# A change to a kernel

A Trainium2 kernel in raw Bass. Each change is traced through the code before it is run; then its result is given, and at the end why.

## The inputs

From the reference program:

~~~python
D_MODEL = 1024
BATCH = 1
SEQ = 512
DEPTH = 2
N_MIXERS = 2
SSM_GROUP = 16
SSM_GROUPS = D_MODEL // SSM_GROUP
SSM_STATE = 64
CONV_WIDTH = 3
FFN_HIDDEN = ((8 * D_MODEL + 3 * 256 - 1) // (3 * 256)) * 256
N_SSM_LAYERS = (DEPTH + 1) // 2
N_CONV_LAYERS = DEPTH // 2
RMS_EPS = 1e-6
DT_MIN = 1e-3
DT_MAX = 1e-1
N_ATTN_LAYERS = (DEPTH + 1) // 2
N_HGRN_LAYERS = DEPTH // 2
ATTN_HEAD_DIM = 64
ATTN_HEADS = D_MODEL // ATTN_HEAD_DIM
DILATED_PATTERNS = ((128, 1), (512, 4), (2048, 16))
N_GROUPS = len(DILATED_PATTERNS)
ROPE_THETA = 10000.0
HGRN_EXPAND = 128
HGRN_HEADS = D_MODEL // HGRN_EXPAND
HGRN_DK = HGRN_EXPAND
HGRN_DV = D_MODEL // HGRN_HEADS
HGRN_CHUNK = 64
D_FF = 4 * D_MODEL
LN_EPS = 1e-5
DEEPNORM_ALPHA = (2 * DEPTH) ** 0.25
DEEPNORM_BETA = (8 * DEPTH) ** -0.25
F32 = jnp.float32
_drawn_inputs = setup_inputs
def setup_inputs(seed=0):
    out = dict(first_inputs(seed))
    for name, value in second_inputs(seed + 1).items():
        if name != "x":
            out[name + "_2"] = value
    return out
def setup_inputs(seed=0):
    import zlib
    import numpy as np
    out = dict(_drawn_inputs(seed))
    spreads = {}
    factors = {'norm1_g': 4.498,
     'norm2_g': 6.319,
     'b_ada': 2.91,
     'ssm_a_re': 64.0,
     'ssm_a_im': 47.384,
     'ssm_log_step': 55.64,
     'ssm_b_re': 64.0,
     'ssm_b_im': 64.0,
     'ssm_c_re': 64.0,
     'ssm_c_im': 64.0,
     'final_g': 2.819,
     'hgrn_norm_g_2': 24.077,
     'lb_logits_2': 8.0}
    for name, (base, spread) in spreads.items():
        noise = np.random.default_rng([zlib.crc32(name.encode()), seed]).standard_normal(out[name].shape)
        drawn = base * np.exp(spread * noise) if base else spread * noise
        out[name] = __import__('jax').numpy.asarray(drawn.astype(out[name].dtype))
    for name, factor in factors.items():
        out[name] = (out[name] * factor).astype(out[name].dtype)
    return out
~~~

## The kernel

This version passes the check below. Parts that the changes do not touch are left out, as marked.

~~~python
import itertools
import math
from contextlib import ExitStack
import numpy as np
from concourse import mybir
from concourse.alu_op_type import AluOpType as ALU
F32 = mybir.dt.float32
F32R = mybir.dt.float32r
BF16 = mybir.dt.bfloat16
I32 = mybir.dt.int32
ACT = mybir.ActivationFunctionType
AX = mybir.AxisListType
# ... lines 13 to 15 left out
KT = D // P
HALF = 4 * 512
# ... lines 18 to 34 left out
P_FFN_B = P_CONVO + 2
P_ATTN = P_FFN_B + 17
P_ATTNO = P_ATTN + 24
# ... lines 38 to 53 left out
LAST = {1: P_FFN_A - 1, 2: P_CONV - 1, 3: P_FFN_B - 1, 4: P_ATTN - 1, 5: P_FFN_C - 1, 6: P_HGRN - 1, 7: P_FFN_D - 1, 8: N_PAIRS - 1}
# ... lines 55 to 61 left out
    before = 0 if n == 1 else 10 + 12 * (n - 2)
# ... lines 63 to 67 left out
    before = 0 if n == 1 else 7 + 9 * (n - 2)
# ... lines 69 to 75 left out
def half_width(p):
    if P_CONV <= p < P_CONVO:
        return (4 * 384, 4 * 384)
    if P_ATTN <= p < P_ATTNO:
        return (4 * 384, 4 * 384)
    if P_HGRN <= p < P_HGRNO:
        return (2048, 2048) if p in (P_HGRN, P_HGRNO - 1) else (1024, 1024)
    if p in (P_FFN_A + 15, P_FFN_A + 16, P_FFN_B + 15, P_FFN_B + 16):
        return (2048, 1024)
    return (2048, 2048)
def build(nc, xT, xU, cT, cC, adap, adaw, bada, norms, s5a, s5bc, s5d, wstream, convw, lnp, hgn, lbl,
          rot, masks, hmask, consts, jsel, gsel, out):
    with ExitStack() as ctx:
        masks = masks.bitcast(BF16)
        def sem(name):
            return ctx.enter_context(nc.semaphore(name))
# ... lines 92 to 111 left out
        raw = sb("raw", [P, 2, HALF])
# ... lines 113 to 135 left out
        ct = sb("ct", [P, 2 * T], c=s5)
        GS = sb("GS", [P, P + 8], c=s5)
        ABg = sb("ABg", [P, 8, 16], c=s5)
        JS = sb("JS", [1, 8, P], c=s5)
        prm = sb("prm", [P, 24, 32], c=s5)
        AP_ = sb("AP_", [P, 2, 9, 32], c=s5)
        QP = sb("QP", [P, 2, 8, 32], c=s5)
        AB_f = sb("AB_f", [P, 2, KT], c=s5)
        FT = sb("FT", [P, 2, 4, P], c=s5)
        Kf = sb("Kf", [P, 8, 64], c=s5)
        u_s = sb("u_s", [P, 2, T], c=s5)
        U_s = sb("U_s", [P, 2, 8, NC_S5], c=s5)
        rt = sb("rt", [P, 2, 4 * NC_S5], c=s5)
        Xin = sb("Xin", [P, 2, 4, NC_S5 + 1], c=s5)
        Yi = sb("Yi", [P, 8, 4, 16], c=s5)
        yv = sb("yv", [P, T], c=s5)
        s5.close()
        Hh = sb("Hh", [P, KT, T], F32R)
        Hl = sb("Hl", [P, KT, T], F32R)
        ws = ExitStack()
        Wh = sb("Wh", [P, 2, 2 * HALF], F32R, c=ws)
        Wl = sb("Wl", [P, 2, 2 * HALF], F32R, c=ws)
        ws.close()
        WhA, WlA, QKb = [], [], []
        for w, name in ((WhA, "WhA"), (WlA, "WlA")):
            for s in range(2):
                w.append(sb(name + str(s), [P, 8 * 384], F32R))
                QKb.append(sb(name + "_QK" + str(s), [P, 2, T]))
        tmp = sb("tmp", [P, 4, T])
        nv = sb("nv", [P, 3, T])
        mu = sb("mu", [P, T])
        SQA = nv[:, 1, :]
        at = ExitStack()
        ROT = tmp[:, 2:4, :]
        MK = sb("MK", [P, 4, 512], BF16, c=at)
        QK = sb("QK", [P, 6, T], c=at)
        V0 = sb("V0", [P, 6, P], c=at)
        V12 = sb("V12", [P, 4, 2 * P], c=at)
        QKT = ([QKb[x // 2][:, x % 2, :] for x in range(6)], [QK[:, x, :] for x in range(6)])
        swp = (mu, Rn)
        Pr = (nv[:, 0, :], nv[:, 1, :])
        PT = (nv[:, 2, :], sq[:, 0, :])
        V0T = sq[:, 1, :]
        sm = sb("sm", [P, 2, 4], c=at)
        at.close()
        hg = ExitStack()
        HM = sb("HM", [P, 4, P], c=hg)
        RST = sb("RST", [P, T], c=hg)
        HQ, HKD, HKE, HS0, HS1 = (sb(n, [P, T], c=hg) for n in ("HQ", "HKD", "HKE", "HS0", "HS1"))
        Hq = (HQ, sq[:, 1, :])
        Hkd = (HKD, tmp[:, 1, :])
        Hke = (HKE, tmp[:, 2, :])
        Hf = (HS1, nv[:, 0, :])
        Hb = (HS0, tmp[:, 0, :])
        Heb = (tmp[:, 3, :], nv[:, 2, :])
        Hemb = (mu, nv[:, 1, :])
        HkT = (HS0, mu)
        Ham = (HS1, tmp[:, 0, :])
        Hv = (nv[:, 0, :], nv[:, 2, :])
        Hln = (nv[:, 1, :], HS0)
        Hr = (Rn, HS1)
        Hon = tmp[:, 3, :]
        HV = sb("HV", [P, 4, 256], c=hg)
        SS = sb("SS", [P, 7, P], c=hg)
        hg.close()
        cv = ExitStack()
        CVb = sb("CVb", [P, 2 + T], c=cv)
        adab = sb("adab", [P, 2, HALF], c=cv)
        c_act2 = sb("c_act2", [P, D], c=cv)
        bada2 = sb("bada2", [P, 80], c=cv)
        cv.close()
        consts_in = sem("consts_in")
        s5a_in, bc_in, c_in, cst_in = sem("s5a_in"), sem("bc_in"), sem("c_in"), sem("cst_in")
        land_in = [sem("land_in" + str(i)) for i in range(4)]
        ada_pe, rho_done = sem("ada_pe"), sem("rho_done")
        x_in = sem("x_in")
        xu_in, xu2_in = sem("xu_in"), sem("xu2_in")
        late_in = sem("late_in")
        raw_in = [sem("raw_in0"), sem("raw_in1")]
        ada2_in = [sem("ada2_in0"), sem("ada2_in1")]
        ada2_used, c2_in, c2_act = sem("ada2_used"), sem("c2_in"), sem("c2_act")
        split_h = sem("split_h")
        split_l = sem("split_l")
        acc_ready = sem("acc_ready")
        free_act = sem("free_act")
        free_dve = sem("free_dve")
        out_done = sem("out_done")
        v_ord = sem("v_ord")
        a_ord = sem("a_ord")
        nm_x = sem("nm_x")
        nm_sq = sem("nm_sq")
        nm_sa = sem("nm_sa")
        nm_mm = sem("nm_mm")
        nm_xs = sem("nm_xs")
        nm_mean = sem("nm_mean")
        nm_v = sem("nm_v")
        nm_r0 = sem("nm_r0")
        nm_t = sem("nm_t")
        nm_h = sem("nm_h")
        nm_l = sem("nm_l")
        nm_xb = sem("nm_xb")
        nm_m2, nm_ctr, nm_y = sem("nm_m2"), sem("nm_ctr"), sem("nm_y")
        acc_half = sem("acc_half")
        class Order:
            def __init__(self, eng, s):
                self.eng, self.s, self.n = eng, s, 0
            def step(self, ins):
                ins.then_inc(self.s, 1)
                self.n += 1
            def sync(self):
                self.eng.wait_ge(self.s, self.n)
            def link(self, ins):
                self.step(ins)
                self.sync()
        s5_s = {n: sem("s5_" + n) for n in (
            "fir", "mods", "cact", "ab", "sel", "rn", "ru", "abu", "tab", "e", "f", "tr", "ftc", "kx", "kf", "inc",
            "xin", "inter", "yi", "y", "gh", "gl", "xr", "us", "xu", "u", "f1", "row", "col", "rnp", "bb", "nc", "prm_a", "prm_v", "rot1")}
        lb_diff, lb_done = sem("lb_diff"), sem("lb_done")
        hid_t = sem("hid_t")
        hid_f = sem("hid_f")
        hid_h = sem("hid_h")
        hid_l = sem("hid_l")
        at_s = {n: sem("at_" + n) for n in (
            "swap",
            "qf",
            "swf",
            "qk",
            "v0t",
            "v0x",
            "v0",
            "v",
            "s",
            "max",
            "p",
            "pn",
            "pt",
            "ptc",
            "o",
            "otl")}
        def by_block(a, f):
            return a[:, 256 * f:256 * f + 256].rearrange("p (b r n) -> p r b n", b=4, r=2)
        def by_class2(a, f):
            return a[:, 256 * f:256 * f + 256].rearrange("p (r b n) -> p r b n", r=2, b=4)
        def w_part(w, wa, p, h, n):
            if P_ATTN <= p < P_ATTNO:
                return wa[p % 2][:, h * n:(h + 1) * n]
            return w[:, p % 2, h * HALF:h * HALF + n]
        def w_high(p, h, n):
            return w_part(Wh, WhA, p, h, n)
        def w_low(p, h, n):
            return w_part(Wl, WlA, p, h, n)
        def attn_bank(un, i):
            return (11 * un + i) % 4
        hg_s = {n: sem("hg_" + n) for n in (
            "sf",
            "f",
            "k1",
            "ln",
            "b",
            "bd",
            "ex",
            "sg",
            "qd",
            "ke",
            "kd",
            "v",
# ... lines 302 to 338 left out
        def _(sp):
# ... lines 340 to 343 left out
            for a in range(2):
                sp.dma_start(raw[:, a, :], adap[a]).then_inc(raw_in[a], 16)
# ... lines 346 to 351 left out
            for a in range(6, N_ADA_PE):
                sp.wait_ge(ada_pe, a - 5)
                sp.dma_start(raw[:, a % 2, :], adap[a]).then_inc(raw_in[a % 2], 16)
# ... lines 355 to 358 left out
            def load(p, widths):
                for h in range(2):
                    if isinstance(p, int) and p == 0:
                        sp.wait_ge(ada_pe, N_ADA_PE - 1 + h)
                    else:
                        sp.wait_ge(split_l, 2 * p - 1 + h)
                    sp.dma_start(raw[:, h, 0:widths[h]], wstream[p][:, h * HALF:h * HALF + widths[h]]).then_inc(raw_in[h], 16)
            def load_run(first, end):
                with sp.Fori(0, end - first) as i:
                    load(first + i, half_width(first))
            def load_swiglu(first):
                load_run(first, first + 15)
                load(first + 15, half_width(first + 15))
                load(first + 16, half_width(first + 16))
            load(0, half_width(0))
# ... lines 374 to 378 left out
            load(P_ATTN, half_width(P_ATTN))
            load(P_ATTN + 1, half_width(P_ATTN + 1))
# ... lines 381 to 383 left out
            load_run(P_ATTN + 2, P_ATTNO)
# ... lines 385 to 389 left out
            load(P_HGRN, half_width(P_HGRN))
# ... lines 391 to 402 left out
        def _(pe):
# ... lines 404 to 420 left out
            for k in range(N_ADA_PE):
# ... lines 422 to 431 left out
                else:
                    pe.wait_ge(raw_in[k % 2], 16 if k < 2 else 32)
                    w = raw[:, k % 2, :]
# ... lines 435 to 520 left out
            def wait_pair(p):
                pe.wait_ge(split_l, 2 * p + 2)
# ... lines 523 to 657 left out
            def attn_k_half(m, k, h):
# ... lines 659 to 661 left out
                mm(o, WhA[P_ATTN % 2][:, c0:c0 + P], hl, start=k == 0, stop=False)
                mm(o, WlA[P_ATTN % 2][:, c0:c0 + P], hh, start=False, stop=False)
                return mm(o, WhA[P_ATTN % 2][:, c0:c0 + P], hh, start=False, stop=k == KT - 1)
            def attn_tile(un, i):
                p, m = P_ATTN + 3 * un + i // 3, i % 3
                if m == 0:
                    pe.wait_ge(split_l, 2 * p + 2)
# ... lines 669 to 672 left out
            def attn_values(un, i):
                p = P_ATTN + 3 * un + 2
# ... lines 675 to 699 left out
            def scores(un, r):
                if r == 0:
                    pe.wait_ge(at_s["qk"], 6 * (un + 1))
                    if un == 0:
                        pe.wait_ge(late_in, 16 * 6)
                        pe.wait_ge(free_act, P_ATTN)
                        pe.wait_ge(free_dve, P_ATTN)
# ... lines 707 to 743 left out
            for un in range(8):
                if un == 0:
                    wait_pair(P_ATTN)
# ... lines 747 to 876 left out
            def unit_fill(un):
                fp, qp, vp = hgrn_parts(un)
                def fill(i):
                    if i == 0:
                        pe.wait_ge(split_l, 2 * vp[0] + 2)
# ... lines 882 to 889 left out
                    elif i == 4:
                        pe.wait_ge(split_l, 2 * fp[0] + 2)
                        pe.wait_ge(hg_s["st"], 2 * un)
                        hg_tile(fp, 0, 0, range(4))
                    else:
                        hg_tile(fp, 0, 0, range(4, KT), 1)
                        hg_tile(fp, 1, 1, range(KT), 3)
                        pe.wait_ge(split_l, 2 * qp[0] + 2)
# ... lines 898 to 902 left out
            def last_fill(i):
                fp, qp, vp = hgrn_parts(3)
                if i == 0:
                    pe.wait_ge(split_l, 2 * fp[0] + 2)
# ... lines 907 to 909 left out
                elif i == 4:
                    pe.wait_ge(split_l, 2 * qp[0] + 2)
# ... lines 912 to 925 left out
            def out_fill(i):
                if i == 0:
                    pe.wait_ge(split_l, 2 * P_HGRNO + 2)
# ... lines 929 to 958 left out
        def _(act):
# ... lines 960 to 978 left out
            def split(p, widths):
                s = p % 2
                for h in range(2):
# ... lines 982 to 984 left out
                    nc.scalar.copy(w_high(p, h, widths[h]), raw[:, h, 0:widths[h]]).then_inc(split_h, 1)
            def split_half(p, h):
# ... lines 987 to 991 left out
                w = half_width(p)[h]
                nc.scalar.copy(w_high(p, h, w), raw[:, h, 0:w]).then_inc(split_h, 1)
            SECOND = {2: P_CONV + 1, 5: P_FFN_C + 1, 7: P_FFN_D + 1}
            def ahead(p):
                if p + 1 in SECOND.values():
                    split_half(p + 1, 1)
                elif p + 1 < N_PAIRS:
                    split(p + 1, half_width(p + 1))
            def normed(n, h, ks, shift):
                c = half(h)
                for k in ks:
                    act.wait_ge(nm_t, normed_done(n, k, h))
                    if shift is None:
                        nc.scalar.copy(class_half(Hh[:, k, :], h), X[:, k, c].rearrange("p (n r) -> p n r", r=4)).then_inc(nm_h, 1)
                        continue
                    t = tmp[:, k % 4, c]
                    if n == 8:
                        if h and k >= 4:
                            t = centred(0)[:, k - 4, :]
                        A(X[:, k, c], t, ACT.Identity, bias=shift(k), scale=LNP[:, 6, k:k + 1]).then_inc(nm_l, 1)
                        continue
                    A(Hh[:, k, c], t, ACT.Identity, bias=shift(k)).then_inc(nm_h, 1)
                    if n in LN_INDEX:
                        A(X[:, k, c], t, ACT.Identity, bias=shift(k)).then_inc(nm_xb, 1)
            def norm(n, shift=None):
# ... lines 1017 to 1022 left out
                normed(n, 0, (0, 1), shift)
                squares(n, (4, 5), 1)
                normed(n, 0, (2, 3), shift)
                squares(n, (6, 7), 1)
                normed(n, 0, (4, 5), shift)
                if n == 4:
                    split_half(P_ATTN + 1, 0)
                    rsqrt_estimate(n, 1)
                    normed(n, 0, (6, 7), shift)
                    split_half(P_ATTN + 1, 1)
                else:
                    normed(n, 0, (6, 7), shift)
# ... lines 1035 to 1040 left out
                normed(n, 1, range(KT - 2 if n == 8 else KT), shift)
# ... lines 1042 to 1088 left out
            for t in range(KT):
# ... lines 1090 to 1103 left out
                if t == KT - 2:
                    split(0, half_width(0))
            act.wait_ge(s5_s["gl"], KT)
            for j in range(4):
# ... lines 1108 to 1123 left out
                if j < 3:
                    act.wait_ge(hid_t, 2 * j + 2)
                    act.sem_inc(free_act, 1)
# ... lines 1127 to 1136 left out
            normed(1, 0, (0, 1), shift1)
            gate_half1(0)
            squares(1, (6,), 1)
            normed(1, 0, (2, 3), shift1)
            gate_half1(1)
            act.wait_ge(hid_t, 10)
            act.sem_inc(free_act, 1)
            nc.scalar.preload_act_table_set("natural_log_exp_and_others")
            squares(1, (7,), 1)
            normed(1, 0, range(4, KT), shift1)
            rsqrt_estimate(1, 1)
            normed(1, 1, range(KT), shift1)
            hc = [10, 0]
            def act_free(n_hid_t):
                act.wait_ge(hid_t, n_hid_t)
                act.sem_inc(free_act, 1)
# ... lines 1153 to 1167 left out
            def down_pair(p):
                ahead(p)
                act.sem_inc(free_act, 1)
# ... lines 1171 to 1202 left out
            def attn_swap(un, i):
                n = 6 * un + i
                act.wait_ge(acc_ready, 4 * (P_ATTN + 3 * un + i // 3) + i % 3 + 1)
# ... lines 1206 to 1221 left out
            def attn_v0t(un):
                act.wait_ge(acc_ready, 4 * (P_ATTN + 3 * un + 2) + 1)
# ... lines 1224 to 1227 left out
            def attn_v12(un, i):
                act.wait_ge(acc_ready, 4 * (P_ATTN + 3 * un + 2) + i - 4)
# ... lines 1230 to 1236 left out
            for un in range(8):
                p = P_ATTN + 3 * un
                for i in range(9):
                    if i == 0:
                        if un:
                            attn_v12(un - 1, 8)
                            attn_v0(un - 1)
                            act.sem_inc(free_act, 3)
# ... lines 1245 to 1259 left out
            act.sem_inc(free_act, 2)
# ... lines 1261 to 1266 left out
            act.sem_inc(free_act, 1)
            act.sem_inc(free_act, 1)
# ... lines 1269 to 1360 left out
            act.sem_inc(free_act, P_HGRNO - P_HGRN)
            hg_core(3, P_HGRNO + 1, None)
            act.sem_inc(free_act, 1)
# ... lines 1364 to 1368 left out
        def _(dve):
# ... lines 1370 to 1373 left out
            def low(p, widths):
                s = p % 2
                for h in range(2):
                    dve.wait_ge(split_h, 2 * p + h + 1)
                    w = w_high(p, h, widths[h]).bitcast(F32)
                    TT(w_low(p, h, widths[h]), raw[:, h, 0:widths[h]], w, ALU.subtract).then_inc(split_l, 1)
            def low_half(p, h):
                dve.wait_ge(split_h, 2 * p + h + 1)
                w = half_width(p)[h]
                TT(w_low(p, h, w), raw[:, h, 0:w], w_high(p, h, w).bitcast(F32), ALU.subtract).then_inc(split_l, 1)
            def ahead(p):
                if p + 1 < N_PAIRS:
                    low(p + 1, half_width(p + 1))
# ... lines 1387 to 1468 left out
            def double(k, lo, hi):
# ... lines 1470 to 1477 left out
                step(TT(CS[:, 0, lo:hi, n:2 * n], p0[:, 1], p1[:, 0], ALU.subtract))
# ... lines 1479 to 1518 left out
            def s5_states(t):
# ... lines 1520 to 1529 left out
                step(TT(Q[:, 1], Q[:, 1], rt[:, 0], ALU.subtract))
# ... lines 1531 to 1540 left out
                step(TT(Xin[:, 0, :, 1:], q[0], r2[1], ALU.subtract))
                step(TT(Xin[:, 1, :, 1:], q[1], r2[0], ALU.add))
                sync()
                dve.sem_inc(s5_s["xin"], 1)
            def s5_low(t):
                dve.wait_ge(s5_s["gh"], t + 1)
                TT(Gl[:, t, :], PS[:, 7, :], Gh[:, t, :].bitcast(F32), ALU.subtract).then_inc(s5_s["gl"], 1)
# ... lines 1548 to 1577 left out
            for t in range(KT):
# ... lines 1579 to 1582 left out
                if t == KT - 1:
                    s5_kf(t)
                    low(0, half_width(0))
# ... lines 1586 to 1611 left out
            for j in range(4):
# ... lines 1613 to 1622 left out
                if j == 3:
                    link(TT(MODS[:, 24:40], MODS[:, 24:40], bada2[:, 8:24], ALU.add))
                    link(STT(AM[:, 1, :], MODS[:, 32:40], 1.0, NRM[:, 1, :], ALU.add, ALU.mult))
                    dve.sem_inc(s5_s["mods"], 1)
# ... lines 1627 to 1631 left out
                if j == 3:
                    low_half(P_FFN_A, 0)
# ... lines 1634 to 1641 left out
                dve.sem_inc(free_dve, 1)
# ... lines 1643 to 1658 left out
            def rstd(n, h, early=False):
                gain, bias, eps = NORM[n]
                ln, b, c = LN_INDEX.get(n), norm_bank(n, h), half(h)
                if ln is not None:
# ... lines 1663 to 1667 left out
                    if n == 8:
                        for k in (0, 2):
                            step(TT(tmp[:, k:k + 2, c], X[:, k:k + 2, c], twice(mu[:, c]), ALU.subtract))
                    else:
                        for k in range(AHEAD):
                            step(TT(tmp[:, k % 4, c], X[:, k, c], mu[:, c], ALU.subtract))
# ... lines 1674 to 1682 left out
            def scaled(n, k, h):
# ... lines 1684 to 1686 left out
                if n in LN_INDEX:
                    if k >= AHEAD:
                        link(TT(t, X[:, k, c], mu[:, c], ALU.subtract))
# ... lines 1690 to 1694 left out
            def last_pair(k):
                c = half(0)
                t = tmp[:, k % 4:k % 4 + 2, c]
                if k >= 4:
                    dve.wait_ge(nm_l, normed_done(8, k - 3, 0))
                    link(TT(t, X[:, k:k + 2, c], twice(mu[:, c]), ALU.subtract))
                TT(t, t, twice(Rn[:, c]), ALU.mult).then_inc(nm_t, 2)
            def last_half():
# ... lines 1703 to 1705 left out
                STT(nv[:, 2, c], PS[:, b, c], LN_EPS, mu[:, c], ALU.add, ALU.subtract).then_inc(nm_v, 1)
# ... lines 1707 to 1719 left out
                for k in (6, 7):
                    TS(X[:, k, c], centred(1)[:, k - 6, :], LNP[:, 6, k:k + 1], LNP[:, 7, k:k + 1], ALU.mult, ALU.add).then_inc(nm_y, 1)
            def lowp(n, k, h):
                gain, bias, eps = NORM[n]
                c = half(h)
                hh = Hh[:, k, :].bitcast(F32)
                dve.wait_ge(nm_h, normed_done(n, k, h))
                if bias is None:
                    TT(class_half(Hl[:, k, :], h), X[:, k, c].rearrange("p (n r) -> p n r", r=4), class_half(hh, h), ALU.subtract).then_inc(nm_l, 1)
                else:
                    STT(Hl[:, k, c], tmp[:, k % 4, c], bias(k), hh[:, c], ALU.add, ALU.subtract).then_inc(nm_l, 1)
            def normed(n, h, ks):
                for k in ks:
                    if n == 8:
                        if k % 2 == 0:
                            last_pair(k)
                        continue
                    if k == 0:
                        scaled(n, 0, h)
                    if k + 1 < KT:
                        scaled(n, k + 1, h)
                    lowp(n, k, h)
            for m in range(2):
                gated_tile(m, 0)
            add_square(1, 6, 0)
            low_half(P_FFN_A, 1)
            rstd(1, 0)
            normed(1, 0, (0, 1))
            gated_tile(0, 1)
            normed(1, 0, (2, 3))
            gated_tile(1, 1)
            add_square(1, 6, 1)
            dve.wait_ge(nm_x, tiles_done(1, 7, 1))
            dve.sem_inc(free_dve, 1)
            normed(1, 0, range(4, KT))
            rstd(1, 1)
            normed(1, 1, range(KT))
            def last_down(p, n, add):
                ln = LN_INDEX.get(n)
                def tiles(k, h):
                    c = half(h)
                    if k == 6 and h == 1:
                        add_square(n, 4, 1)
                        add_square(n, 5, 1)
                    if k == 4 and h == 0:
                        for x in range(1, 4):
                            add_square(n, x)
                    if h:
                        dve.wait_ge(acc_ready, 4 * p + k - 2)
                    else:
                        dve.wait_ge(acc_half, 2 * (n - 1) + k // 2 - 1)
                    add(k, PS[:, 4 * (p % 2) + 2 * h + k // 2 - 2, :].rearrange("p (m n) -> p m n", m=2), c)
                    if ln is not None:
                        for x in (k, k + 1) if k == 4 else (k,):
                            dve.wait_ge(nm_x, tiles_done(n, x, h))
                            sync()
                            ins = TT(nv[:, 0, c], nv[:, 0, c], X[:, x, c], ALU.add)
                            if n == 8 and h == 1 and x == KT - 2:
                                link(ins)
                                STT(nv[:, 0, c], nv[:, 0, c], -1.0, X[:, KT - 1, c], ALU.mult, ALU.subtract).then_inc(nm_xs, 1)
                            elif x < KT - 2:
                                step(ins)
                            else:
                                ins.then_inc(nm_xs, 1)
                    if k == 4 and h == 0:
                        add_square(n, 4, 0)
                        add_square(n, 5, 0)
                    if k == 6:
                        add_square(n, 6, h)
                ahead(p)
                tiles(4, 0)
                tiles(6, 0)
                rstd(n, 0)
                normed(n, 0, (0, 1))
                tiles(4, 1)
                normed(n, 0, (2, 3))
                tiles(6, 1)
                dve.wait_ge(nm_x, tiles_done(n, 7, 1))
                dve.sem_inc(free_dve, 1)
                if n == 4:
# ... lines 1800 to 1806 stand in the diff
                    if n == 8:
# ... lines 1808 to 1817 stand in the diff
                TT(Gl[:, g, :], tmp[:, t % 4, :], Gh[:, g, :].bitcast(F32), ALU.subtract).then_inc(hid_l, 1)
            def up_swiglu(p, g0):
                ahead(p)
                for m in range(2):
                    t = hc[1] + m
                    dve.wait_ge(hid_t, hc[0] + m + 1)
                    dve.wait_ge(acc_ready, 4 * p + 3 + m)
                    TT(tmp[:, t % 4, :], PS[:, 4 * (p % 2) + 2 + m, :], tmp[:, t % 4, :], ALU.mult).then_inc(hid_f, 1)
                dve.wait_ge(hid_f, 10 + hc[1] + 2)
                dve.sem_inc(free_dve, 1)
                for m in range(2):
                    hidden_out(hc[1] + m, g0 + m)
                hc[0] += 2
                hc[1] += 2
            def down(p, m0, add, final=None, ln=False, fetch=True):
                if fetch:
                    ahead(p)
                for m in range(4):
                    dve.wait_ge(acc_ready, 4 * p + m + 1)
                    ins = add(m0 + m, PS[:, 4 * (p % 2) + m, :], slice(0, T))
                    if final is None:
                        step(ins)
                        continue
                    ins.then_inc(nm_x, 1)
                    k = m0 + m
                    if ln and k:
                        dve.wait_ge(nm_x, tiles_done(final, k, 0))
                        sync()
                        step(TT(nv[:, 0, :], X[:, 0, :] if k == 1 else nv[:, 0, :], X[:, k, :], ALU.add))
                if final is None:
                    sync()
                else:
                    dve.wait_ge(nm_x, tiles_done(final, m0 + 3, 0))
                dve.sem_inc(free_dve, 1)
            def gated(g2):
                return lambda k, ps, c: STT(X[:, k, c], ps, MODS[:, g2 + k:g2 + k + 1], X[:, k, c], ALU.mult, ALU.add)
            def swiglu(p0, g2, n):
                p = p0
                for tiles in DFF_CHUNKS0:
                    for j in range(tiles // 2):
                        up_swiglu(p, 2 * j)
                        if P_FFN_A <= p < P_FFN_A + 14:
                            ada2(12 + 2 * (p - P_FFN_A))
                            ada2(12 + 2 * (p - P_FFN_A) + 1)
                        if p == P_FFN_A + 1:
                            dve.wait_ge(ada2_used, 16)
                            link(TT(MODS[:, 40:48], MODS[:, 40:48], bada2[:, 24:32], ALU.add))
                        p += 1
                    for d in range(2):
                        if tiles == DFF_CHUNKS0[2] and d == 1:
                            if n == 2:
                                dve.wait_ge(ada2_used, len(ADA2))
                                link(TT(MODS[:, 48:96], MODS[:, 48:96], bada2[:, 32:80], ALU.add))
                                for i, c0 in ((2, 56), (3, 80)):
                                    link(STT(AM[:, i, :], MODS[:, c0:c0 + 8], 1.0, NRM[:, i, :], ALU.add, ALU.mult))
                                dve.sem_inc(s5_s["mods"], 1)
                            last_down(p, n, gated2(g2))
                        else:
                            down(p, 4 * d, gated(g2), n if tiles == DFF_CHUNKS0[2] else None)
                        if P_FFN_A <= p < P_FFN_A + 14:
                            ada2(12 + 2 * (p - P_FFN_A))
                            ada2(12 + 2 * (p - P_FFN_A) + 1)
                        p += 1
            def gated2(g2):
                def add(k, ps, c):
                    for m in range(2):
                        STT(X[:, k + m, c], ps[:, m, :], MODS[:, g2 + k + m:g2 + k + m + 1], X[:, k + m, c], ALU.mult, ALU.add).then_inc(nm_x, 1)
                return add
            def deepnorm(first, n_xb=0):
                def scaled_add(k, ps, c):
                    if n_xb:
                        dve.wait_ge(nm_xb, n_xb)
                    return STT(X[:, k, c], X[:, k, c], ALPHA, ps, ALU.mult, ALU.add)
                if first:
                    return scaled_add
                return lambda k, ps, c: TT(X[:, k, c], X[:, k, c], ps, ALU.add)
            def deepnorm2(first, n_xb=0):
                def add(k, ps, c):
                    x = X[:, k:k + 2, c]
                    if n_xb:
# ... lines 1898 to 1903 left out
            def sq_relu(p0, n):
                for ci in range(4):
                    for j in range(2):
# ... lines 1907 to 1912 left out
                        dve.sem_inc(free_dve, 1)
# ... lines 1914 to 1924 left out
            TT(LB[:, 2, :], LB[:, 1, :], LB[:, 0, :], ALU.subtract).then_inc(lb_diff, 1)
            link(V_.memset(CVb[:, 0:2], 0.0))
            for j in range(8):
# ... lines 1928 to 1939 left out
                dve.sem_inc(free_dve, 1)
                dve.wait_ge(hid_h, t + 1)
                TT(Gl[:, j, :], tmp[:, 3, :], Gh[:, j, :].bitcast(F32), ALU.subtract).then_inc(hid_l, 1)
# ... lines 1943 to 1978 left out
            def attn_out(un, lo=0, hi=4, bank=6):
# ... lines 1980 to 1983 left out
                ins = TT(Gl[:, un, :].rearrange("p (n r) -> p r n", r=4)[:, lo:hi, :], src, high.bitcast(F32), ALU.subtract)
# ... lines 1985 to 1988 left out
            for un in range(8):
                p = P_ATTN + 3 * un
                for i in range(9):
# ... lines 1992 to 1999 left out
                    if i % 3 < 2 and (un or i > 1):
                        low_half(p + i // 3 + 1, i % 3)
                dve.sem_inc(free_dve, 3 if un < 7 else 2)
            for r in range(4):
                attn_max(7, r)
                attn_weights(7, r)
                if r < 2:
                    low_half(P_ATTNO + 1, r)
# ... lines 2008 to 2010 left out
            dve.sem_inc(free_dve, 1)
# ... lines 2012 to 2016 left out
            def hg_gates(un):
# ... lines 2018 to 2026 left out
                for h in range(2):
# ... lines 2028 to 2032 left out
                    TT(Hf[h][:, :].rearrange("p (c i) -> p c i", i=64), bb[:, :, 63:64].broadcast_to([P, 8, 64]), bb, ALU.subtract).then_inc(hg_s["bd"], 1)
# ... lines 2034 to 2046 left out
            def low_next(p):
                for h in range(2):
                    low_half(p, h)
# ... lines 2050 to 2074 left out
            def hg_low(un, h):
                g = 2 * un + h
                dve.wait_ge(hg_s["gh"], g + 1)
                TT(Gl[:, g, :], Hon[:, :], Gh[:, g, :].bitcast(F32), ALU.subtract).then_inc(hg_s["gl"], 1)
                dve.wait_ge(hg_s["gl"], g + 1)
            def hg_core(un, p2, p3):
# ... lines 2081 to 2085 left out
                if un == 3:
                    low_half(p3, 0)
                    low_half(p3, 1)
# ... lines 2089 to 2096 left out
                low_half(p2, 0)
                hg_states(un, 1)
                low_half(p2, 1)
                hg_variance(un, 0)
                low_half(p3, 0)
                hg_normed(un, 0)
                hg_variance(un, 1)
                low_half(p3, 1)
# ... lines 2105 to 2113 left out
            dve.sem_inc(free_dve, P_HGRNO - P_HGRN)
# ... lines 2115 to 2119 left out
        def _(pool):
# ... lines 2121 to 2124 left out
                n[0] += 1
                pool.wait_ge(pord, n[0])
            pord = sem("pool_ord")
            TTg = g_.tensor_tensor
            def step(ins):
                ins.then_inc(pord, 1)
                n[0] += 1
            ar, ai = AP_[:, 0, :, :], AP_[:, 1, :, :]
            pr, lr, li = [prm[:, i, :] for i in range(24)], prm[:, 0, :], S5A[:, 1, :]
            part = etmp[:, :, :, :, :].rearrange("p c l i h -> p (c l i h)").rearrange("p (x j i) -> p x j i", x=4, i=32)
            def products4(xr, xi, yr, yi, n):
                step(TTg(part[:, 0, 0:n], xr, yr, ALU.mult))
                step(TTg(part[:, 1, 0:n], xi, yi, ALU.mult))
                step(TTg(part[:, 2, 0:n], xr, yi, ALU.mult))
                link(TTg(part[:, 3, 0:n], xi, yr, ALU.mult))
            def sums2(dr, di, n):
                step(TTg(dr, part[:, 0, 0:n], part[:, 1, 0:n], ALU.subtract))
                link(TTg(di, part[:, 2, 0:n], part[:, 3, 0:n], ALU.add))
            def rep(x, n):
                return x.rearrange("p (o i) -> p o i", o=1).broadcast_to([P, n, 32])
            def square(n):
                products4(ar[:, 1:n + 1, :], ai[:, 1:n + 1, :], rep(ar[:, n, :], n), rep(ai[:, n, :], n), n)
            def squared(n):
                sums2(ar[:, n + 1:2 * n + 1, :], ai[:, n + 1:2 * n + 1, :], n)
            pool.wait_ge(s5_s["rot1"], 1)
            square(1)
            step(TTg(pr[18], pr[16], lr, ALU.mult))
            step(TTg(pr[19], ai[:, 1, :], li, ALU.mult))
            step(TTg(pr[20], ai[:, 1, :], lr, ALU.mult))
            step(TTg(pr[21], pr[16], li, ALU.mult))
            squared(1)
            step(TTg(pr[18], pr[18], pr[19], ALU.add))
            step(TTg(pr[20], pr[20], pr[21], ALU.subtract))
            square(2)
            step(TTg(QP[:, 0, 0, :], pr[18], pr[17], ALU.mult))
            step(TTg(QP[:, 1, 0, :], pr[20], pr[17], ALU.mult))
            squared(2)
            square(4)
            squared(4)
            products4(ar[:, 1:8, :], ai[:, 1:8, :], rep(QP[:, 0, 0, :], 7), rep(QP[:, 1, 0, :], 7), 7)
            sums2(QP[:, 0, 1:8, :], QP[:, 1, 1:8, :], 7)
            pool.sem_inc(s5_s["tab"], 1)
            def s5_f(t):
                b = t % 2
                if t:
                    pool.wait_ge(s5_s["f"], t)
                link(TTg(ftmp[:, 0], qcoef(t, 0), bmat(t, 0), ALU.mult))
                link(TTg(ftmp[:, 1], qcoef(t, 1), bmat(t, 1), ALU.mult))
                if t >= 2:
                    pool.wait_ge(s5_s["tr"], 2 * t - 2)
                    pool.wait_ge(s5_s["bb"], t - 1)
                TTg(Ft[:, b, 0], ftmp[:, 0], ftmp[:, 1], ALU.subtract).then_inc(s5_s["f"], 1)
            def s5_e(t):
                b, i0 = t % 2, 4 * t
                def coef(c):
                    return AP_[:, c, 1:, i0:i0 + 4].rearrange("p j (i o) -> p j i o", o=1).broadcast_to([P, 8, 4, 16])
                def mat(m):
                    return m[:, i0:i0 + 4, :].rearrange("p (o i) h -> p o i h", o=1).broadcast_to([P, 8, 4, 16])
                cr, ci = BC[:, 2], BC[:, 3]
                pool.wait_ge(s5_s["e"] if t else s5_s["nc"], max(t, 1))
                link(TTg(etmp[:, 0], coef(0), mat(cr), ALU.mult))
                link(TTg(etmp[:, 1], coef(1), mat(ci), ALU.mult))
                if t >= 2:
                    pool.wait_ge(s5_s["kx"], t - 1)
                    pool.wait_ge(s5_s["inter"], t - 1)
                link(TTg(Et[:, b, 0], etmp[:, 0], etmp[:, 1], ALU.subtract))
                link(TTg(etmp[:, 0], coef(0), mat(nC[:, 1]), ALU.mult))
                link(TTg(etmp[:, 1], coef(1), mat(nC[:, 0]), ALU.mult))
                TTg(Et[:, b, 1], etmp[:, 0], etmp[:, 1], ALU.add).then_inc(s5_s["e"], 1)
            pool.wait_ge(bc_in, 16)
            s5_f(0)
            for t in range(KT):
                if t + 1 < KT:
                    s5_f(t + 1)
                s5_e(t)
            pool.wait_ge(s5_s["gl"], KT)
            pool.wait_ge(s5_s["y"], KT)
            pool.dma_start(c_act2[:, :], cT).then_inc(c2_in, 16)
            pool.dma_start(bada2[:, :], bada[:, 16:96]).then_inc(c2_in, 16)
            for a in range(len(ADA2)):
# ... lines 2205 to 2210 stand in the diff
           ffn_w_up_2, ffn_w_down_2):
    f = np.float32
    def col(v):
        v = np.asarray(v).reshape(*np.shape(v)[:-1], KT, P)
        return np.ascontiguousarray(np.moveaxis(v, -1, 0))
    x = np.asarray(x)[0]
    a = {}
    a["xT"] = np.ascontiguousarray(x.T.reshape(KT, P, T).transpose(1, 0, 2))
    a["xU"] = np.ascontiguousarray(x.reshape(NC_S5, CL, 64, 16)[:, ::-1].transpose(1, 3, 2, 0).reshape(P, 64, NC_S5))
    a["cT"] = np.ascontiguousarray(np.broadcast_to(np.asarray(c), (P, D)))
    a["cC"] = np.ascontiguousarray(np.asarray(c).reshape(KT, P).T)
    a["adap"] = np.ascontiguousarray(np.asarray(w_ada)[0][:, 0:HALF].reshape(KT, P, HALF))
    wa1 = np.asarray(w_ada).transpose(0, 2, 1).reshape(2 * N_ADA, 2, P, D).transpose(0, 2, 1, 3).reshape(2 * N_ADA, P, HALF)
    a["adaw"] = np.ascontiguousarray(wa1[N_ADA_PE:])
    a["bada"] = np.ascontiguousarray(np.asarray(b_ada).reshape(96, P).T)
    n1, n2 = np.asarray(norm1_g), np.asarray(norm2_g)
    a["norms"] = col(np.stack([n1[0], n2[0], n1[1], n2[1], np.asarray(final_g)]))
    def states(v):
        v = np.asarray(v)
        v = v.reshape(8, 2, 4, 64, *v.shape[2:])
        v = np.moveaxis(v, (1, 3), (0, 1))
        return np.ascontiguousarray(v.reshape(P, 32, *v.shape[4:]))
    ls = np.broadcast_to(np.asarray(ssm_log_step)[0][:, None], (64, 64))
    a["s5a"] = np.ascontiguousarray(np.stack([states(np.asarray(ssm_a_re)[0]), states(np.asarray(ssm_a_im)[0]), states(ls)], 1))
    a["s5bc"] = np.ascontiguousarray(np.stack([states(np.asarray(ssm_b_re)[0]), states(np.asarray(ssm_b_im)[0]),
                                               states(np.asarray(ssm_c_re)[0].transpose(0, 2, 1)), states(np.asarray(ssm_c_im)[0].transpose(0, 2, 1))], 1))
    a["s5d"] = col(np.asarray(ssm_d)[0])
    pairs = []
    def add(w):
        k = w.shape[0] // P
        n = w.shape[1]
        w = np.ascontiguousarray(w).reshape(k, P, n).transpose(1, 0, 2)
        blk = np.zeros((P, 2, HALF), f)
        blk[:, 0, :4 * n] = w[:, 0:4].reshape(P, -1)
        blk[:, 1, :(k - 4) * n] = w[:, 4:].reshape(P, -1)
        pairs.append(blk.reshape(P, 2 * HALF))
    wo = np.asarray(ssm_w_out)[0]
    for j in range(4):
        add(np.concatenate([wo[:, 256 * j:256 * j + 256], wo[:, D + 256 * j:D + 256 * j + 256]], 1))
    def swiglu(wi, wd):
        h = 0
        for tiles in DFF_CHUNKS0:
            for j in range(tiles // 2):
                c0 = h + 256 * j
                add(np.concatenate([wi[:, c0:c0 + 256], wi[:, FFN0 + c0:FFN0 + c0 + 256]], 1))
            for d_ in range(2):
                add(wd[h:h + tiles * P, 512 * d_:512 * d_ + 512])
            h += tiles * P
    swiglu(np.asarray(w_ffn_in)[0], np.asarray(w_ffn_out)[0])
    wc = np.asarray(conv_w_in)[0].reshape(D, 3, 8, P)
    for j in range(8):
        add(wc[:, :, j].reshape(D, 384))
    for j in range(2):
        add(np.asarray(conv_w_out)[0][:, 512 * j:512 * j + 512])
    swiglu(np.asarray(w_ffn_in)[1], np.asarray(w_ffn_out)[1])
    wa = np.asarray(attn_w_in_2)[0].reshape(D, 3, 3, 8, P)
    for un in range(8):
        add(np.concatenate([wa[:, 0, 0, un], wa[:, 0, 1, un], wa[:, 1, 0, un]], 1))
        add(np.concatenate([wa[:, 1, 1, un], wa[:, 2, 0, un], wa[:, 2, 1, un]], 1))
        add(np.concatenate([wa[:, 0, 2, un], wa[:, 1, 2, un], wa[:, 2, 2, un]], 1))
    for j in range(2):
        add(np.asarray(attn_w_out_2)[0][:, 512 * j:512 * j + 512])
    def sq_relu(wu, wd):
        for ci in range(4):
            for j in range(2):
                add(wu[:, 1024 * ci + 512 * j:1024 * ci + 512 * j + 512])
            for j in range(2):
                add(wd[1024 * ci:1024 * ci + 1024, 512 * j:512 * j + 512])
    sq_relu(np.asarray(ffn_w_up_2)[0], np.asarray(ffn_w_down_2)[0])
    wh = np.asarray(hgrn_w_in_2)[0].reshape(D, 3, 4, 256)
    add(np.concatenate([wh[:, 1, 0], wh[:, 0, 0]], 1))
    add(wh[:, 2, 0])
    for un in range(1, 3):
        for i in (2, 1, 0):
            add(wh[:, i, un])
    add(wh[:, 1, 3])
    add(np.concatenate([wh[:, 0, 3], wh[:, 2, 3]], 1))
    for j in range(2):
        add(np.asarray(hgrn_w_out_2)[0][:, 512 * j:512 * j + 512])
    sq_relu(np.asarray(ffn_w_up_2)[1], np.asarray(ffn_w_down_2)[1])
# ... lines 2291 to 2347 left out
~~~

## The check

Each version is built for the chip and then run in the instruction-level simulator with its race detector on. The run must end, and the outputs must be finite and agree with the reference within bounds. A version can fail by a data race, a semaphore race, a deadlock, NaN or inf, wrong values, a read of memory that it has not written, or a refusal by the build. The simulator fills memory that was never written with NaN and refuses most reads of bytes that still belong to an earlier tile. The race detector takes semaphore waits and drains, with what follows from them, as order. Queue order serves between TensorE's matmuls and transposes, except in the row-tile case below; on another engine it does not order a compute instruction's write after an earlier compute instruction's read, whatever the distance. It also counts as data races, when nothing orders them, two engines on one PSUM bank and 32-partition quadrant, reads included; two matmuls from different row tiles of one tiling mode into one bank and quadrant; and two Pool instructions in which different Q7 cores both read or both write the same 16 partitions, the cores being counted from each operand's start partition. A wait on an engine's compute instruction covers its earlier compute instructions. Most reads of SBUF or PSUM bytes last written under another tensor's name are refused, padding included.

## Change 1, to the kernel above

~~~diff
--- before.py
+++ after.py
@@ -1800,7 +1800,6 @@
                     normed(n, 0, (4, 5))
                     rstd(n, 1, early=True)
                     normed(n, 0, (6, 7))
-                    low_half(P_ATTN + 1, 0)
                     rstd_end(n, 1)
                 else:
                     normed(n, 0, range(4, KT))
@@ -1808,10 +1807,7 @@
                         last_half()
                         return
                     rstd(n, 1)
-                normed(n, 1, range(4))
-                if n == 4:
-                    low_half(P_ATTN + 1, 1)
-                normed(n, 1, range(4, KT))
+                normed(n, 1, range(KT))
             hc = [10, 0]
             def hidden_out(t, g):
                 dve.wait_ge(hid_h, t + 1)
@@ -2205,6 +2201,11 @@
                 if a >= 2:
                     pool.wait_ge(ada2_used, a - 1)
                 pool.dma_start(adab[:, a % 2, :], adaw[ADA2[a] - N_ADA_PE]).then_inc(ada2_in[a % 2], 16)
+            for h in range(2):
+                p = P_ATTN + 1
+                w = half_width(p)[h]
+                pool.wait_ge(split_h, 2 * p + h + 1)
+                TTg(w_low(p, h, w), raw[:, h, 0:w], w_high(p, h, w).bitcast(F32), ALU.subtract).then_inc(split_l, 1)
 def layout(x, c, norm1_g, norm2_g, w_ada, b_ada, ssm_a_re, ssm_a_im, ssm_log_step, ssm_b_re, ssm_b_im, ssm_c_re, ssm_c_im,
            ssm_d, ssm_w_out, conv_w_in, conv_w, conv_w_out, w_ffn_in, w_ffn_out, final_g, attn_w_in_2, attn_w_out_2,
            hgrn_w_in_2, hgrn_w_out_2, hgrn_norm_g_2, lb_logits_2, ln_mix_g_2, ln_mix_b_2, ln_ffn_g_2, ln_ffn_b_2,
~~~

### Trace

1. Hunks in order.
   - Hunk 1 drops DVE's `low_half(P_ATTN + 1, 0)` before `rstd_end(n, 1)`.
   - Hunk 2 drops `low_half(P_ATTN + 1, 1)` and joins `normed(n, 1, range(4))` and `range(4, KT)`.
   - Hunk 3 adds two Pool subtractions after the ada2 DMAs. They read `raw[:, h, 0:1536]` and `WhA`, write `WlA[(P_ATTN + 1) % 2]`, wait on `split_h`, and raise `split_l`.

2. Operands. `half_width(P_ATTN + 1)` is (1536, 1536), so half 0 is columns 0:1536 and half 1 is 1536:3072 of the 3072-wide `WlA`. All are SBUF at partition 0, so GpSimd may touch them and each Q7 core keeps its 16 partitions. `w_low`, `w_high`, `raw`, `split_h` and `split_l` are in the enclosing scope. `n` on Pool is a list and is not rebound; `p` and `w` are new. The subtraction is the same fp32 formula into the same F32R tensor.

3. Let A = P_ATTN. Before the Pool code, DVE has raised `split_l` to 2A+2, through `ahead(p)` at the head of `last_down` for pair A-1. Pool half 0 must be 2A+3 and half 1 must be 2A+4.

4. Could Pool half 0 arrive before DVE's low of A, half 1, and satisfy a wait for 2A+2? Pool waits `split_h` at 2A+3. ACT makes it in `split_half(P_ATTN + 1, 0)`, after `normed(n, 0, (4, 5), shift)`, which waits `nm_t`. DVE raises that `nm_t` after `ahead(p)`, and a wait on a DVE instruction covers earlier ones. DVE's 2A+2 therefore precedes 2A+3. SP's load of A+1, half 1, waits for 2A+2 and is met by DVE alone.

5. Are the raw data and high part ready? The waits are 2(A+1)+1 = 2A+3 and 2A+4, exactly ACT's two copies. Each ACT copy read the landed raw half. RAW on both sources is closed.

6. Write-after-read on `WlA`: its bytes overlap the closed `Wl`. A slot is 12288 B of WlA plus 4096 B of QK, equal to Wl's 16384 B per slot, so pair A+1 lies over pair A-1. DVE used to have its own `acc_ready` wait 4(A-1)+4 in `tiles(6, 1)` first. Pool has only `split_h`. ACT itself overwrites the matching Wh slot, so its split must follow the last PE reads there. Its wait lies in lines 987 to 991, left out. In `attn_k_half` the Wh·hh product follows the Wl product for each k; if the down tiles share that order, ACT's wait also covers Wl reads. Nothing printed contradicts it.

7. Reuse afterwards. SP reloads raw half 0 for A+2 at `split_l` 2(A+2)-1 = 2A+3, which is Pool half 0; half 1 reloads at 2A+4. PE's `attn_tile(0, 3)` waits 2(A+1)+2 = 2A+4. WhA and WlA of this slot are rewritten for A+3 after PE's use of A+1, hence after Pool.

8. Could DVE's next increment, A+2 half 0, overtake Pool half 1? `load` releases that raw half at 2A+3 only, so the load alone does not order it after Pool half 1. DVE reaches `low_half(p + i // 3 + 1, i % 3)` with un = 0 at i = 3, since i = 0, 1 are skipped. ACT's `attn_swap(0, 3)` waits `acc_ready` 4(A+1)+1, a PE tile that itself needed 2A+4. If the stage for i = 3 precedes the split or DVE's low, Pool half 1 is ordered. DVE lines 1992 to 1999 and ACT lines 1245 to 1259 are left out. This remains the exposed place: if neither consumes tile 3 first, SP's wait for 2A+4 has two possible sources.

9. Middle and last trips: at un = 1, i = 0 DVE makes A+4 half 0; at un = 7 the count continues, and `low_half(P_ATTNO + 1, r)` ends the part. Totals are unchanged, because two increments moved engines. By then the Pool pair is long behind PE's wait.

10. Deadlock? Pool's last ada2 DMA waits `ada2_used` at len-1. DVE waits for `len(ADA2)` during FFN_A, far earlier, so Pool is free. ACT's split of A+1 does not wait for Pool, and DVE's norm no longer waits on it.

11. Removed waits: DVE loses `split_h` 2A+3 and 2A+4 inside norm 4. With shift None, ACT copies X to Hh, and `lowp` waits `nm_h` for each k itself. The ACT estimate feeds `rstd_end`, which followed the removed call; its wait is not printed, but ACT issues the estimate after the first split only, so `split_h` 2A+3 never covered it. PE reads of Hl still depend on `nm_l` increments, not on DVE's low part.

12. The riskiest new access is the shared `split_l` count between Pool half 1 and DVE's A+2 half 0. `attn_tile`'s wait for 2A+4 closes it through tile 3, subject to unseen lines. Next is the WlA overwrite, closed by `pool.wait_ge(split_h, ...)`. No printed line yields a certain failure, so the forecast is a pass, with a semaphore race as the alternative.

Verdict before the run: it passes the check (chance of passing: 73 in 100).

### Result

The version failed with a semaphore race.

~~~text
SemaphoreRace: DVE (I-20574) increments semaphore 123:split_l from 100 to 101 and is not ordered after SP (I-23380)'s wait for it >= 100, which can be met by Pool (I-23346) (incremented it to 100) and also by this update: on hardware the wait may pass after either.
~~~

## Trying a fix

Step 8 named it: Pool half 1 raises split_l to 100 (2 * 48 + 4), DVE's low half 0 of pair 50 to 101. SP's wait for 100 needs both ordered. DVE must wait for 100 before that call, its first increment after Pool's.

~~~diff
--- before.py
+++ after.py
@@ -1995,4 +1995,6 @@
                         attn_out(un - 1)
                     if i % 3 < 2 and (un or i > 1):
+                        if un == 0 and i == 3:
+                            dve.wait_ge(split_l, 2 * P_ATTN + 4)
                         low_half(p + i // 3 + 1, i % 3)
                 dve.sem_inc(free_dve, 3 if un < 7 else 2)
~~~

DVE's step to 101 then follows Pool's step to 100, which is the increment SP and PE counted, so no waiter can be met by the wrong one. Only DVE itself can go past 100, so the new wait is exact. Pool needs just ACT's two splits in norm 4, which precede the attention loop, so a deadlock is unlikely. A second fault in left-out lines, such as reuse of the WlA slot, is the remaining risk. Chance of passing: 87 in 100.

The patched version passed the check.

The pass confirms that the new wait in `low_half`'s branch orders DVE's 101 after Pool's 100; the patched version was not run on a chip. It cures the fault and keeps both Pool subtractions. It gives up DVE running past that point while Pool's half 1 is unfinished. "Pool needs just ACT's two splits" is incomplete: `pool.wait_ge(ada2_used, a - 1)` stands before them. The `WlA` order still rests on left-out lines.

## Why change 1 failed

The rule: an increment that a `wait_ge` did not count is safe when ordered after the wait, or after the increments the wait counted; ordered after neither, it races if the wait can also be met by it. Before the change DVE made both increments, in program order, which supplied the second form.

If DVE runs ahead of Pool on a chip, its increment can complete the count and let SP overwrite `raw[:, 1]` under Pool's read. The report means that the left-out lines hold no wait that forbids it.

The trace in hindsight. Step 8 reached the exact pair, rightly noted that "the load alone does not order it after Pool half 1", and asked a question that would have settled the case: whether DVE's increment follows Pool's. It left the answer to lines not shown.

The printed code shows how the increment gets by. What SP issues after its wait for 100 is the load of half 1, while `low_half(50, 0)` waits for `split_h` 101, ACT's copy of half 0, whose load needs only 99. Step 12 then let `attn_tile`'s wait for 2A+4 close the place. That wait holds PE, and no printed call shows DVE or ACT consuming tile 3 before the increment; the report shows that none does so in time.

Step 10 also miscounted: the last ada2 DMA waits `a - 1` with `a` = `len(ADA2)` - 1, so `len(ADA2)` - 2; its conclusion stands. The `WlA` overwrite, ranked second, is unchanged in the patched version, where Pool still has only its `split_h` wait, and it drew no report.

To carry over. When one increment of a counted semaphore moves to another engine, take each wait on that count and check that the next increment by the old engine is ordered after the wait, or after the increments that the wait counted. A wait held by a third engine supplies that order only if the old engine in turn waits on something that follows it.
